# A change to a kernel

A Trainium2 kernel in raw Bass. Each change is traced through the code before it is run; then its result is given, and at the end why.

## The inputs

From the reference program:

~~~python
D_MODEL = 1024
BATCH = 1
SEQ = 512
DEPTH = 1
D_MIX = D_MODEL
ATTN_WIDTH = D_MIX // 2
SSM_WIDTH = D_MIX - ATTN_WIDTH
QK_NOPE_DIM = 128
QK_ROPE_DIM = 64
V_HEAD_DIM = 128
N_ATTN_HEADS = ATTN_WIDTH // V_HEAD_DIM
Q_RANK = D_MODEL // 4
KV_RANK = D_MODEL // 8
ROPE_THETA = 10000.0
Q_BLOCK = 128
SSM_GROUP_CH = 16
SSM_GROUPS = SSM_WIDTH // SSM_GROUP_CH
SSM_STATE = 64
DT_MIN = 1e-3
DT_MAX = 1e-1
EPS = 1e-6
SPLITS = (Q_RANK, KV_RANK, QK_ROPE_DIM, ATTN_WIDTH, SSM_WIDTH, SSM_WIDTH)
D_IN = sum(SPLITS)
DEPTH_2 = 2
HEAD_DIM = 64
N_NSA_HEADS = 8
N_NSA_KV = 2
NSA_GROUP = N_NSA_HEADS // N_NSA_KV
N_FOX_HEADS = 8
MIX_WIDTH = (N_NSA_HEADS + N_FOX_HEADS) * HEAD_DIM
N_BRANCH = 3
CMP_LEN = 32
CMP_STRIDE = 16
CMP_HIDDEN = 256
SEL_BLOCK = 64
SEL_TOPK = 16
WINDOW = 512
SEL_Q_BLOCK = 32
ROPE_THETA_2 = 500000.0
ROPE_DIMS = HEAD_DIM // 4
D_FF = 4 * D_MODEL
NORM_EPS = 1e-6
NEG_INF = -1e30
FORCED_SCORE = 1e4
NSA_Q_COLS = N_NSA_HEADS * HEAD_DIM
def setup_inputs(seed=0):
    out = dict(first_inputs(seed))
    for name, value in second_inputs(seed + 1).items():
        if name != "x":
            out[name + "_2"] = value
    return out
def setup_inputs(seed=0):
    import zlib
    import numpy as np
    out = dict(_drawn_inputs(seed))
    spreads = {}
    factors = {'s5_lam_re': 200.0,
     'b_glu': 8.0,
     'b_nsa_gate_2': 36.326,
     'cmp_pos_k_2': 8.0,
     'cmp_b1_k_2': 64.0,
     'cmp_b2_k_2': 200.0,
     'cmp_b1_v_2': 8.0,
     'cmp_b2_v_2': 6.528,
     's5_lam_im': 24.896,
     's5_log_dt': 26.168,
     's5_b_re': 34.376,
     's5_b_im': 34.432,
     's5_c_re': 34.008,
     's5_c_im': 34.472}
    for name, (base, spread) in spreads.items():
        noise = np.random.default_rng([zlib.crc32(name.encode()), seed]).standard_normal(out[name].shape)
        drawn = base * np.exp(spread * noise) if base else spread * noise
        out[name] = __import__('jax').numpy.asarray(drawn.astype(out[name].dtype))
    for name, factor in factors.items():
        out[name] = (out[name] * factor).astype(out[name].dtype)
    return out
~~~

## The kernel

This version passes the check below. Parts that the changes do not touch are left out, as marked.

~~~python
from contextlib import ExitStack
from collections import namedtuple
import numpy as np
import concourse.bass as bass
from concourse import mybir
F32 = mybir.dt.float32
F32R = mybir.dt.float32r
I32 = mybir.dt.int32
ALU = mybir.AluOpType
ACT = mybir.ActivationFunctionType
AX_X = mybir.AxisListType.X
P = 128
SEQ = 512
D = 1024
T = SEQ // P
# ... lines 16 to 19 left out
WIDE = 512
G, CH, ST = 32, 16, 64
L = 8
NC = SEQ // L
NQ, GQ = 4, 8
# ... lines 25 to 29 left out
NCMP = (SEQ - CMP_LEN) // CMP_STRIDE + 1
# ... lines 31 to 42 left out
J_OUT, J_MLP = NPJ, NPJ + KD
NSPLIT = J_MLP + 2 * NF
NU, NU2 = 96, 48
ROWS = 128
def rope_table_2():
    half = HD // 4 // 2
# ... lines 49 to 55 left out
def swap_matrix(block, half, sign=1.0):
# ... lines 57 to 62 left out
def constants():
# ... lines 64 to 73 left out
    col = np.zeros((P, 8), np.float32)
    col[:, 0] = np.tile(inv1, 4)
    col[:, 1] = np.tile(np.repeat([-1.0, 1.0], 32), 2)
# ... lines 77 to 89 left out
        self.slot = self.landed = 0
        self.free = []
ONE_SEMS = (
# ... lines 93 to 99 stand in the diff
    "m1ix_ps m1ix").split()
TWO_PI = 2 * np.pi
PI2_A = 6.28125
# ... lines 103 to 107 left out
DQ = 2 * GQ
NK = L + 1
# ... lines 110 to 124 left out
    for half in range(2):
        quad(f"wo{half}", [((0, 512), t_blocks(a["w_out"][0], (512 * half, 512 * half + 512)))], sem.out_ps, 6 + 2 * half)
def build(nc, a, out, first=True, second=True):
# ... lines 128 to 140 left out
    with ExitStack() as ctx:
        sem = namedtuple("Semaphores", names)(*[ctx.enter_context(nc.semaphore("s_" + n)) for n in names])
# ... lines 143 to 146 left out
        psum = ctx.enter_context(nc.psum_tensor("ps", [P, 8, 512], F32))
        ps = [psum[:, b, :] for b in range(8)]
        X = sb("X", T, D)
        at_HT = nc.sbuf_base
        HT = sb("HT", KD, SEQ)
        at_WR = nc.sbuf_base
        WR = sb("WR", NS, 1024)
        ident, swap2 = sb("ident", P), sb("swap2", P)
        tri, cos2, sin2 = sb("tri", SEQ), sb("cos2", SEQ), sb("sin2", SEQ)
        cmask, valid = sb("cmask", T, 32), sb("valid", T)
        rows, cols = sb("rows", P), sb("cols", ROWS)
# ... lines 158 to 170 left out
        BIGW = 28672
        at_BIG = nc.sbuf_base
        BIG = sb("BIG", BIGW)
# ... lines 174 to 176 left out
        def carve(at, *shape):
            n = int(np.prod(shape))
            assert at + n <= BIGW, (at, n)
            v = BIG[:, at:at + n]
            if len(shape) == 2:
                v = v.rearrange("p (a b) -> p a b", b=shape[1])
            if len(shape) == 3:
                v = v.rearrange("p (a b c) -> p a b c", b=shape[1], c=shape[2])
            return v
# ... lines 186 to 197 left out
        WH_FIRST = parts("WH_FIRST", at_BIG + 4 * 6144, 8, 1024)
        WH_LAST = parts("WH_LAST", at_BIG + 4 * (A0 + 3072), 4, 1024)
        WH_MLP = [parts(f"WH_MLP{i}", at_BIG + 4 * n, 1024) for i, n in enumerate((12288, 13312, 15360, 16384))]
        WH_N1 = parts("WH_N1", at_BIG + 4 * (A0 + 4608), 4, 2, 288)
        WH_OUT = parts("WH_OUT", at_BIG, 6, 1024)
        WH_OUT6, WH_OUT7 = parts("WH_OUT6", at_BIG + 4 * 14336, 1024), parts("WH_OUT7", at_BIG + 4 * 6144, 1024)
        HL_MIX = [carve(17408, KD, SEQ), parts("HL_MIX", at_BIG + 4 * 17408, KD, SEQ)]
# ... lines 205 to 214 left out
        R_NORM, R_B1, R_POS, R_B2K, R_BF = 19, 51, 59, 123, 125
# ... lines 216 to 299 left out
        def parts_of(l, j):
            name, i, width = split_of(j)
            u = by_name[f"{name}_{l}"]
            if j < NPJ:
                hi = WH_FIRST[:, j % 8, :] if j < 16 else WH_LAST[:, j % 4, :]
            elif j < J_MLP:
                hi = (*(WH_OUT[:, k, :] for k in range(6)), WH_OUT6[:], WH_OUT7[:])[j - J_OUT]
            else:
                hi = WH_MLP[j % 4][:]
# ... lines 309 to 312 left out
        def split_hi(act, l, j):
            u, hi, lo, whole = parts_of(l, j)
# ... lines 315 to 327 left out
            nc.scalar.activation(hi, whole, ACT.Copy).then_inc(sem.w_hi, 1)
        def split_lo(eng, l, j):
            u, hi, lo, whole = parts_of(l, j)
# ... lines 331 to 333 left out
            (nc.gpsimd if j < 4 else nc.vector).tensor_tensor(lo, whole, hi.bitcast(F32), ALU.subtract).then_inc(sem.w_lo, 1)
        def split(pe, l, j):
            pe.wait_ge(sem.w_lo, NSPLIT * l + j + 1)
            _, hi, lo, _ = parts_of(l, j)
# ... lines 338 to 342 left out
        def norm_square(act, v, t, ready):
# ... lines 344 to 348 left out
            nc.scalar.activation(junk if v else BIG[:, 6144:6144 + D], X[:, t, :], ACT.Square, accum_out=ss[:, t:t + 1]).then_inc(sem.sq, 1)
# ... lines 350 to 364 left out
        def norm_transpose(pe, v, t):
            pe.wait_ge(sem.xn, T * v + t + 1)
            for half in range(2):
                if v == 0 and t == 3 and half == 1:
                    pe.wait_ge(sem.cols_ready, 1)
# ... lines 370 to 373 left out
        def norm_evacuate_one(engine, queue, t, half):
            i = 2 * t + half
            queue.wait_ge(sem.xT, i + 1)
            for k in range(4):
                src = ps[norm_bank(0, t, half)][:, P * k:P * k + P].rearrange("p (c i) -> p i c", i=L)
                dst = HT[:, 4 * half + k, :].rearrange("p (i c) -> p i c", i=L)[:, :, t * (P // L):(t + 1) * (P // L)]
# ... lines 380 to 398 left out
        def norm_hi(act, v, low, t):
            for i in (2 * t, 2 * t + 1):
                hi, _, whole = norm_parts(low, i)
                act.wait_ge(sem.x_gained, 8 * (v - 1) + i + 1)
                nc.scalar.activation(hi, whole, ACT.Copy).then_inc(sem.x_hi, 1)
        def norm_lo(pool, v, low, t):
            for i in (2 * t, 2 * t + 1):
                hi, lo, whole = norm_parts(low, i)
                pool.wait_ge(sem.x_hi, 8 * (v - 1) + i + 1)
                nc.gpsimd.tensor_tensor(lo, whole, hi.bitcast(F32), ALU.subtract).then_inc(sem.hT, 1)
# ... lines 409 to 442 left out
        def post_add(dve, w, t):
            dve.wait_ge(sem.post_rstd, T * w + t + 1)
            dve.wait_ge(sem.post_y, 8 * w + order_of(w).index((t, 1)) + 1)
            nc.vector.scalar_tensor_tensor(X[:, t, :], Y[:, t, :], prstd[:, t:t + 1], X[:, t, :],
                                           ALU.mult, ALU.add).then_inc(sem.x_new, 1)
# ... lines 448 to 513 left out
        def dve_link(ins, eng=nc.vector):
            chains["dve"] += 1
            ins.then_inc(sem.dve_chain, 1)
            eng.wait_ge(sem.dve_chain, chains["dve"])
# ... lines 518 to 525 left out
        if first:
            GA, GS = carve(0, T, WIDE), carve(2048, T, WIDE)
            ZT = carve(4096, 4, SEQ)
            YP = carve(6144, T, WIDE)
            ZN = postg[:].rearrange("p (a n) -> p a n", a=2)
            UT = carve(9216, G, NC)
            W1 = carve(11264, DQ, P)
            M3 = carve(13312, DQ, NK * CH)
            U8 = BIG[0:NC, 11264:11264 + G * P].rearrange("p (g n) -> p g n", g=G)
            M1 = carve(15616, DQ, L * CH)
            KT = BIG[0:CH, 11264:11264 + GQ * 240].rearrange("p (g n) -> p g n", g=GQ)
# ... lines 537 to 550 stand in the diff
            PA = BIG[:, 19840:22144].rearrange("p (n g) -> p n g", g=DG)
            LDT = BIG[:, 28176:28240]
            CRE, CIM = BIG[:, 28240:28304], BIG[:, 28304:28368]
            DT_ = BIG[0:CH, 28368:28400]
            DK = BIG[0:CH, 28400:28528].rearrange("p (g n) -> p g n", g=GQ)
            DECAY = BIG[:, 28528:28592]
            zss, zms, zrs = BIG[:, 28592:28594], BIG[:, 28594:28596], BIG[:, 28596:28604].rearrange("p (t n) -> p t n", n=2)
            QN, KN = carve(8192, H1, SEQ), carve(10240, H1, SEQ)
            QR, V1 = carve(12288, 2, SEQ), carve(13312, T, WIDE)
            COS1, SIN1 = BIG[:, 15360:15872], BIG[:, 15872:16384]
# ... lines 561 to 569 left out
            col = sb("col", 8)
# ... lines 571 to 573 left out
        def one_params_dma(act):
# ... lines 575 to 579 left out
            for dst, n in ((col, "c_col"), (swap1, "c_swap1"), (turn, "c_turn")):
                act.dma_start(dst[:], a[n]).then_inc(sem.par_in, 16)
            act.dma_start(DROW, a["s5_d"][0].rearrange("(g h) -> g h", h=CH)).then_inc(sem.par_in, 16)
        def one_bc_dma(act, q):
            if q:
                act.wait_ge(sem.b_bar, q)
                act.wait_ge(sem.cT_ps, q)
            gs_ = slice(GQ * q, GQ * q + GQ)
            for d in range(2):
                re, im = (a[n][0, d, gs_].rearrange("g p h -> p g h") for n in ("s5_b_re", "s5_b_im"))
                for dst, parts in ((B1_, (re, im)), (B2_, (im, re))):
                    for o in range(2):
                        act.dma_start(dst[ST * o:ST * o + ST, GQ * d:GQ * d + GQ, :], parts[o]).then_inc(sem.bc_in, 16)
                re, im = (a[n][0, d, gs_].rearrange("g h p -> (g h) p") for n in ("s5_c_re", "s5_c_im"))
                for order, parts in enumerate(((re, im), (im, re))):
                    for o in range(2):
                        act.dma_start(CN[:, 2 * order + d, ST * o:ST * o + ST], parts[o]).then_inc(sem.bc_in, 16)
        N_BC, N_PAR = 16 * 2 * 8, 16 * 9
        def one_pe(pe):
# ... lines 599 to 604 left out
            nc.tensor.transpose(ps[6][0:CH, P:P + G], DROW, ident[0:G, 0:G]).then_inc(sem.par_ps, 1)
# ... lines 606 to 640 left out
            for b in range(4):
                for g in range(8):
                    last = nc.tensor.transpose(ps[b][:, NC * g:NC * g + NC], U8[:, 8 * b + g, :], ident[0:NC, 0:NC])
# ... lines 644 to 646 left out
            pe.wait_ge(sem.uT, 4)
            s5_pe_front(pe, 0, 0)
            gs(1, 0, 4)
# ... lines 650 to 658 stand in the diff
            gs(2)
            s5_pe_outputs(pe, 0)
# ... lines 661 to 674 stand in the diff
            za(0, 6, 8)
            za(1, 0, 6)
            s5_pe_outputs(pe, 1)
# ... lines 678 to 693 stand in the diff
            za(3, 3, 8)
            zT(2)
            ga(0, 0, 2)
            s5_pe_outputs(pe, 2)
# ... lines 698 to 719 stand in the diff
            attention_pe(pe)
            mix_pe(pe)
# ... lines 722 to 730 stand in the diff
            if q:
                pe.wait_ge(sem.st_sb, 2 * q)
            for b in (2 * d, 2 * d + 1):
                if d:
                    pe.wait_ge(sem.w1T, 4 * q + b - 1)
                for j in range(4):
                    last = nc.tensor.transpose(ps[b % 2][:, P * j:P * j + P], M1[:, 4 * b + j, :], ident[:])
                last.then_inc(sem.m1T_ps, 1)
        def s5_pe_minus_i(pe, q, r, d):
# ... lines 740 to 746 stand in the diff
            nc.tensor.matmul(ps[2 + d][:], turn[:], SA[:, GQ * d:GQ * d + GQ, :].rearrange("p g c -> p (g c)"),
                             start=True, stop=True).then_inc(sem.turn_ps, 1)
        def s5_pe_states(pe, q):
            for d in range(2):
                pe.wait_ge(sem.w1T, 4 * q + 3 + d)
                for g in range(GQ):
                    u = UT[:, GQ * q + g, :]
                    last = nc.tensor.matmul(ps[d][:, NC * g:NC * g + NC], W1[:, GQ * d + g, :], u[:, ::-1] if d else u,
                                            start=True, stop=True)
# ... lines 756 to 798 stand in the diff
                pe.wait_ge(sem.v1, m + 1)
                for k in range(4):
                    last = nc.tensor.transpose(ps[m][:, P * k:P * k + P], YG[:, m, P * k:P * k + P], ident[:])
# ... lines 802 to 809 left out
                    last = nc.tensor.matmul(ps[4 + m][:], GT_[:, k, P * m:P * m + P], wv[:, k, :], start=(k == 0), stop=(k == 3))
                last.then_inc(sem.glu_ps, 1)
        def latent_pe(pe):
# ... lines 813 to 825 stand in the diff
                last.then_inc(sem.rq_ps, 1)
            wk = arrived(pe, "ukv")
            for h in range(H1):
# ... lines 829 to 907 left out
        TT2 = nc.vector.tensor_tensor
# ... lines 909 to 925 left out
        def one_params(dve):
# ... lines 927 to 937 left out
            dve.wait_ge(sem.amp, NK)
# ... lines 939 to 982 left out
        def s5_phases(dve, q):
            pg = by_state(q)
            if q:
                dve.wait_ge(sem.m1, 2 * q + 2)
            nc.vector.memset(CC[:, :, 0:1], 1.0)
            dve_link(nc.vector.memset(SS_[:, :, 0:1], 0.0))
            for s in range(6):
                n = 2 ** s
                t = TMP[:, 0:DQ * n].rearrange("p (d g n) -> p d g n", d=2, n=n)
                t2 = TMP[:, 512:512 + DQ * n].rearrange("p (d g n) -> p d g n", d=2, n=n)
                wc, ws = pg(WP[:, 0, s, :], n), pg(WP[:, 1, s, :], n)
                cmul(four(CC)[:, :, :, n:2 * n], four(SS_)[:, :, :, n:2 * n], four(CC)[:, :, :, 0:n], four(SS_)[:, :, :, 0:n],
                     wc, ws, t, t2)
        def s5_weights(dve, q):
            pg = by_state(q)
# ... lines 998 to 1004 stand in the diff
            TT2(t, pg(CIM, CH), four(B2_), ALU.mult)
            TT2(four(BW), pg(CRE, CH), four(B2_), ALU.mult)
            dve_link(TT2(t2, pg(CIM, CH), four(B1_), ALU.mult))
            TT2(four(BB), four(BB), t, ALU.add)
            dve_link(TT2(four(BW), four(BW), t2, ALU.subtract))
            TS(BW.rearrange("p g n -> p (g n)"), BW.rearrange("p g n -> p (g n)"), col[:, 2:3], None, ALU.mult)\
                .then_inc(sem.b_bar, 1)
            dve.wait_ge(sem.b_bar, q + 1)
            if q:
                dve.wait_ge(sem.m1T_ps, 4 * q)
            for d in range(2):
                s5_inputs(q, d).then_inc(sem.m1, 1)
                dve.wait_ge(sem.m1, 2 * q + d + 1)
# ... lines 1018 to 1028 left out
        def s5_taps_basis(dve, q):
            dve.wait_ge(sem.uT_ps, 4)
            if q:
                dve.wait_ge(sem.y_ps, q)
            dve.wait_ge(sem.cT, q + 1)
            for d in range(2):
                s5_powers(q, d).then_inc(sem.m3, 1)
                dve.wait_ge(sem.m3, 2 * q + d + 1)
        def s5_powers(q, d):
            step = slice(0, NK) if d == 0 else slice(NK - 1, None, -1)
            b_ = slice(GQ * d, GQ * d + GQ)
            m = M3[:, b_, :].rearrange("p g (k n) -> p g k n", n=CH)
            t = TMP[:, 0:GQ * NK * CH].rearrange("p (g k n) -> p g k n", g=GQ, n=CH)
            ar, ai = (by_group(v, q, d)[:, :, step][:, :, :, None].to_broadcast([P, GQ, NK, CH]) for v in (AR, AI))
            c1, c2 = (v[:, d, :].rearrange("p (g n) -> p g n", g=GQ)[:, :, None, :].to_broadcast([P, GQ, NK, CH])
                      for v in (C1_, C2_))
            TT2(m, ar, c1, ALU.mult)
            dve_link(TT2(t, ai, c2, ALU.mult))
# ... lines 1047 to 1091 stand in the diff
            for t in range(T):
                norm_evacuate_one(nc.vector, dve, t, 0)
# ... lines 1094 to 1099 stand in the diff
            s5_taps_basis(dve, 0)
            for q in range(NQ):
                s5_main(dve, q)
                if q + 1 < NQ:
# ... lines 1104 to 1108 left out
            dve_link(nc.vector.tensor_copy(ANG[:, 1, :].rearrange("p (i c) -> p i c", i=L), POS.rearrange("p (c i) -> p i c", i=L)))
            dve_link(TS(ang, ANG[:, 1, :], col[:, 0:1], None, ALU.mult))
            reduce_angle(ang, ROT[:, 0, :], ROT[:, 1, :]).then_inc(sem.angle, 1)
            dve.wait_ge(sem.trig, 4)
            TS(SIN1, SIN1, col[:, 1:2], None, ALU.mult).then_inc(sem.angle, 1)
            dve.wait_ge(sem.angle, 2)
            for r in range(3):
# ... lines 1116 to 1120 left out
                TT2(raw, ROT[:, r % 2, :], ps[b][:], ALU.add).then_inc(sem.rope_done, 1)
# ... lines 1122 to 1124 left out
            for m in range(T):
# ... lines 1126 to 1128 left out
                TT2(GTMP[:, m % 2, :], ps[4 + m][:], BGLU, ALU.add).then_inc(sem.glu_x, 1)
# ... lines 1130 to 1167 left out
        def mix1_copy(dve, i, m, row, k0):
            dve.wait_ge(sem.m1ix_ps, i + 1)
            dst = HT[:, k0:k0 + 4, :].rearrange("p k (c i) -> p k i c", i=L)[:, :, 2 * m:2 * m + 2, :]
# ... lines 1171 to 1177 left out
        def one_act(act, post_gain):
# ... lines 1179 to 1186 left out
            for k in range(NK):
                nc.scalar.activation(EA[:, k, :], ER, ACT.Exp, scale=float(k)).then_inc(sem.amp, 1)
# ... lines 1189 to 1191 left out
            for m in range(T):
                act.wait_ge(sem.u_ps, m + 1)
                for i in range(2):
                    dst = U8[:, :, CH * (2 * m + i):CH * (2 * m + i) + CH]
                    last = nc.scalar.activation(dst, ps[m][NC * i:NC * i + NC, :].rearrange("p (g n) -> p g n", g=G), ACT.Copy)
                last.then_inc(sem.u_sb, 1)
            def turned_c(q):
# ... lines 1199 to 1206 stand in the diff
                    if q and b == 0:
                        act.wait_ge(sem.st_ps, 2 * q)
                        act.wait_ge(sem.toep, 128 * q)
                    nc.scalar.activation(W1[:, 4 * b:4 * b + 4, :], ps[b % 2][:].rearrange("p (g n) -> p g n", g=4), ACT.Copy)\
                        .then_inc(sem.w1T, 1)
            def states_out(q):
                for d in range(2):
# ... lines 1214 to 1225 stand in the diff
                    act.wait_ge(sem.y_ps, q)
                for i in range(L):
                    c = CH * (L - 1 - i)
# ... lines 1229 to 1235 stand in the diff
            def ga(m):
                act.wait_ge(sem.ga_ps, m + 1)
                nc.scalar.activation(GA[:, m, :], ps[6 + m % 2][:], ACT.Silu).then_inc(sem.ga, 1)
            def za(m):
# ... lines 1240 to 1252 left out
                nc.scalar.activation(z[:, 256:384], src[:, 256:384], ACT.Copy, scale=zrs[:, m, 1:2]).then_inc(sem.zn, 1)
            def zT(m):
                act.wait_ge(sem.znT_ps, m + 1)
                src = ps[6 + m % 2]
                for k in range(4):
                    last = nc.scalar.activation(ZT[:, k, P * m:P * m + P], src[:, P * k:P * k + P], ACT.Copy,
                                                scale=cols[:, R_QN + k:R_QN + k + 1] if k < 3 else 1.0)
                last.then_inc(sem.znT, 1)
            turned_c(0)
            for b in range(4):
                act.wait_ge(sem.uT_ps, b + 1)
                nc.scalar.activation(UT[:, 8 * b:8 * b + 8, :], ps[b][:].rearrange("p (g c) -> p g c", g=8), ACT.Copy).then_inc(sem.uT, 1)
            weights_turned(0, 0)
# ... lines 1266 to 1273 stand in the diff
            outputs(0)
# ... lines 1275 to 1299 stand in the diff
            outputs(2)
# ... lines 1301 to 1323 stand in the diff
                nc.scalar.activation(QN[:, h, :], ps[h][:], ACT.Copy, scale=-SCALE1).then_inc(sem.qn, 1)
            for r in range(2):
                act.wait_ge(sem.rq_ps, r + 1)
                nc.scalar.activation(QR[:, r, :], ps[4 + r][:], ACT.Copy, scale=-SCALE1).then_inc(sem.rq, 1)
# ... lines 1328 to 1330 left out
            for h in range(H1):
                act.wait_ge(sem.kn_ps, h + 1)
                nc.scalar.activation(KN[:, h, :], ps[h][:], ACT.Copy).then_inc(sem.kn, 1)
            for m in range(T):
                act.wait_ge(sem.v1_ps, m + 1)
                nc.scalar.activation(V1[:, m, :], ps[m][:], ACT.Copy).then_inc(sem.v1, 1)
# ... lines 1337 to 1632 left out
        def two_act(act, l, post_gain):
# ... lines 1634 to 1640 left out
            def evacuate(n):
# ... lines 1642 to 1657 left out
                else:
                    dst, scale = (fq, -SCALE2) if n < 20 else (fk, 1.0)
# ... lines 1660 to 1662 left out
            def gelu_hidden(i):
                act.wait_ge(sem.hid_ps, 2 * l + i + 1)
                for j in range(2):
                    bias = cols[:, R_B1 + 4 * i + 2 * l + j:R_B1 + 4 * i + 2 * l + j + 1]
                    src = ps[6 + i][:, 64 * j:64 * j + 2 * NCMP]
                    if i == 0:
                        dst = hidk[:, j, 0:2 * NCMP]
                    else:
                        dst = hidv[:, j, :, 0:NCMP]
                        src = src.rearrange("p (g n) -> p g n", g=KVG)
                    nc.scalar.activation(dst, src, ACT.Gelu_apprx_tanh, bias=bias).then_inc(sem.hid, 1)
# ... lines 1674 to 1681 left out
            nc.scalar.activation(gx[:], gx[:], ACT.Exp, scale=-1.0).then_inc(sem.gate_e, 1)
# ... lines 1683 to 1687 left out
            nc.scalar.activation(ffm[:], ffm[:], ACT.Exp, scale=-1.0).then_inc(sem.ff_part, 1)
# ... lines 1689 to 1715 left out
            for u in range(NU2 + 4):
# ... lines 1717 to 1723 left out
                if u < NU2:
                    w = P * (t_of(u) + 1)
                    for o in range(2):
# ... lines 1727 to 1730 left out
                        nc.scalar.activation(PR[u % 3][:, o, 0:w], s_bank(u, o)[:, 0:w], ACT.Exp, bias=mn[:, i:i + 1],
                                             scale=-1.0, accum_out=rs[:, 2 * u + o:2 * u + o + 1]).then_inc(sem.s_exp, 1)
# ... lines 1733 to 1777 left out
        def two_dve(dve, l):
# ... lines 1779 to 1782 left out
            def rotate(m):
# ... lines 1784 to 1786 left out
                if m < 2:
                    dst = (ksT, kwT)[m]
# ... lines 1789 to 1849 left out
            nc.vector.tensor_tensor_scan(ffc[:], ones[0:8, 0:1].to_broadcast([8, SEQ]), ffz[:], 0.0, ALU.mult, ALU.add).then_inc(sem.ff_cum, 1)
# ... lines 1851 to 1873 left out
            def masked_least(u, o):
# ... lines 1875 to 1878 left out
                nc.vector.tensor_tensor_reduce(s_bank(u, o)[:, 0:w], s_bank(u, o)[:, 0:w], tri[:, SEQ - w:SEQ], 1.0,
                                               3.0e38, ALU.add, ALU.min, mn[:, i:i + 1]).then_inc(sem.s_masked, 1)
# ... lines 1881 to 1891 left out
            def mixed_rows(group):
                dve.wait_ge(sem.o_ps, NU2 * l + last_unit(group) + 1)
                dst, src = HL_MIX[0][:, group, :], o_bank(group)[:]
                if group < NH // 2:
                    nc.vector.tensor_tensor(dst, src, CO[:, group, :], ALU.add).then_inc(sem.o_sb, 1)
                else:
                    nc.vector.tensor_copy(dst, src).then_inc(sem.o_sb, 1)
# ... lines 1899 to 1960 left out
        def two_pool(pool, l):
# ... lines 1962 to 2003 left out
            for f in range(NF):
# ... lines 2005 to 2010 left out
                nc.gpsimd.tensor_tensor(uT_lo[:, i, :], r, uT_hi[:, i, :].bitcast(F32), ALU.subtract).then_inc(sem.relu_sq, 1)
# ... lines 2012 to 2048 left out
                      (w2k[:, l, :, 0:HD], a["cmp_w2_k_2"][l].rearrange("(j p) d -> p j d", p=P)),
                      (w2k[:, l, :, HD:P], a["cmp_w2_k_2"][l].rearrange("(j p) d -> p j d", p=P)),
                      (w2v[:, l, :, :], a["cmp_w2_v_2"][l].rearrange("(j p) d -> p j d", p=P))]
        N_ROWS1, N_SMALL = 16 * len(vectors1), 16 * len(small)
        N_ROWS = N_ROWS1 + 16 * (len(vectors2) + 3)
        def turn_rows(pe):
            pe.wait_ge(sem.rows_in, N_ROWS)
            nc.tensor.transpose(ps[4][:, 0:ROWS], rows[:], ident[:]).then_inc(sem.cols_ps, 1)
        def copy_cols(dve):
            dve.wait_ge(sem.cols_ps, B1 + 1)
            nc.vector.tensor_copy(cols[:, R_NORM:ROWS], ps[4][:, R_NORM:ROWS]).then_inc(sem.cols_ready, 1)
            dve.wait_ge(sem.cols_ready, B1 + 1)
        def load_rows(queue, rows_, vectors):
            for r, src in vectors:
                k = src.shape[0] // P
                queue.dma_start(rows_[r:r + k, :], src.rearrange("(k p) -> k p", p=P)).then_inc(sem.rows_in, 16)
        def load_small(queue):
            queue.wait_ge(sem.rows_in, N_ROWS1)
            queue.wait_ge(sem.const_set, 6)
            load_rows(queue, rows, vectors2)
            for o in range(2):
                queue.dma_start(rows[R_B2K:R_B2K + DEPTH, HD * o:HD * o + HD], a["cmp_b2_k_2"][0:DEPTH, :]).then_inc(sem.rows_in, 16)
            queue.dma_start(rows[R_BF:R_BF + DEPTH, 0:8], a["b_forget_2"][0:DEPTH, :]).then_inc(sem.rows_in, 16)
            for dst, src in small:
                queue.dma_start(dst, src).then_inc(sem.small_in, 16)
        block = ctx.enter_context(nc.Block())
        @block.sync
        def _(sp):
# ... lines 2077 to 2080 left out
            for u in units:
# ... lines 2082 to 2091 left out
                for where, src in u.pieces:
                    dst = slots(u)
                    if where is not None:
                        width = 512 if u.slots == 4 else P
                    if where is not None and where[0] == "q":
                        _, c, h, n = where
                        dst = dst[:, c:c + h * n].rearrange("p (h n) -> p h n", h=h)
                    elif where is not None:
                        dst = dst.rearrange("p (k c) -> p k c", c=width)[:, 0:src.shape[1], where[0]:where[0] + where[1]]
                    elif len(src.shape) == 3:
                        dst = dst.rearrange("p (k c) -> p k c", c=src.shape[2])[:, 0:src.shape[1], :]
                    else:
                        dst = dst[:, 0:src.shape[1]]
                    sp.dma_start(dst, src).then_inc(wring[u.slot], 16)
            sp.wait_ge(sem.out_done, 16 * T)
        @block.gpsimd
        def _(pool):
            nc.gpsimd.memset(neghalf[:], -0.5).then_inc(sem.const_set, 1)
            nc.gpsimd.memset(rows[:], 0.0).then_inc(sem.const_set, 1)
# ... lines 2111 to 2117 left out
            if second:
                pool.wait_ge(sem.cols_ready, B1 + 1)
# ... lines 2120 to 2123 left out
        def _(act):
            act.dma_start(ident[:], a["c_ident"]).then_inc(sem.consts_in, 16)
# ... lines 2126 to 2132 left out
            if second:
                act.wait_ge(sem.cols_ready, B1 + 1)
# ... lines 2135 to 2142 left out
        def _(pe):
            pe.wait_ge(sem.consts_in, 16)
            pe.wait_ge(sem.const_set, 6)
            if first:
                pe.wait_ge(sem.rows_in, N_ROWS1)
                nc.tensor.transpose(ps[7][:, 0:R_NORM], rows1[:], ident[0:R_NORM, 0:R_NORM]).then_inc(sem.cols_ps, 1)
# ... lines 2149 to 2157 left out
        def _(dve):
            dve.wait_ge(sem.const_set, 6)
            if first:
                dve.wait_ge(sem.cols_ps, 1)
                nc.vector.tensor_copy(cols[:, 0:R_NORM], ps[7][:, 0:R_NORM]).then_inc(sem.cols_ready, 1)
                dve.wait_ge(sem.cols_ready, 1)
# ... lines 2164 to 2194 left out
~~~

## The check

Each version is built for the chip and then run in the instruction-level simulator with its race detector on. The run must end, and the outputs must be finite and agree with the reference within bounds. A version can fail by a data race, a semaphore race, a deadlock, NaN or inf, wrong values, a read of memory that it has not written, or a refusal by the build. The simulator fills memory that was never written with NaN and refuses most reads of bytes that still belong to an earlier tile. The race detector takes semaphore waits and drains, with what follows from them, as order. Queue order serves between TensorE's matmuls and transposes, except in the row-tile case below; on another engine it does not order a compute instruction's write after an earlier compute instruction's read, whatever the distance. It also counts as data races, when nothing orders them, two engines on one PSUM bank and 32-partition quadrant, reads included; two matmuls from different row tiles of one tiling mode into one bank and quadrant; and two Pool instructions in which different Q7 cores both read or both write the same 16 partitions, the cores being counted from each operand's start partition. A wait on an engine's compute instruction covers its earlier compute instructions. Most reads of SBUF or PSUM bytes last written under another tensor's name are refused, padding included.

## Change 1, to the kernel above

~~~diff
--- before.py
+++ after.py
@@ -93,7 +93,7 @@
     "par_in par_ps par dt_e par_exp amp "
     "u_ps u_sb uT_ps uT gs_ps gs za_ps za_sq za_rstd zn znT_ps znT ga_ps ga "
     "pos_in angle trig rope_ps rope_done "
-    "bc_in cT_ps cT b_bar m1 m1T_ps w1T m3 tap_ps tap_sb taps toep st_ps st_sb turn_ps turned state y_ps y_sb yT_ps yp "
+    "bc_in cT_ps cT b_bar m1 m1T_ps w1T m3 tap_ps tap_sb taps toep st_ps st_sb turn_ps turned state y_ps yp "
     "ge geT_ps geT glu_ps glu_x glu_s glu_y mixer_sq mixer_rstd ssm_o "
     "qn_ps qn rq_ps rq kn_ps kn v1_ps v1 "
     "a_s_ps a_min a_exp a_pT_ps a_pT a_o_ps a_o at_o "
@@ -537,14 +537,13 @@
             TMP = BIG[:, 17664:17664 + 1152]
             TT = carve(18816, GQ, P)
             CC, SS_ = carve(19840, DQ, NC), carve(20864, DQ, NC)
-            SA, SV = carve(21888, DQ, NC), carve(22912, DQ, NC)
-            B1_, B2_ = carve(23936, DQ, CH), carve(24192, DQ, CH)
-            BB, BW = carve(24448, DQ, CH), carve(24704, DQ, CH)
-            C1_, C2_ = carve(24960, 2, P), carve(25216, 2, P)
+            SA, SV = carve(21888, DQ, NC), carve(22912, DQ, NC + 1)
+            B1_, B2_ = carve(23952, DQ, CH), carve(24208, DQ, CH)
+            BB, BW = carve(24464, DQ, CH), carve(24720, DQ, CH)
+            C1_, C2_ = carve(27904, 2, P), carve(25216, 2, P)
             CN = carve(25472, 4, P)
             AR, AI = carve(25984, NK, DG), carve(26560, NK, DG)
             WP = BIG[:, 27136:27136 + 2 * 6 * DG].rearrange("p (a n g) -> p a n g", a=2, n=6)
-            YS = BIG[:, 8192:8192 + 512]
             TMP_P = BIG[:, 8704:8704 + 512]
             LAM = BIG[0:DG, 27904:28160].rearrange("p (a n) -> p a n", a=2)
             DROW = BIG[0:G, 28160:28176]
@@ -650,9 +649,8 @@
             s5_pe_front(pe, 0, 1)
             gs(1, 4, 6)
             s5_pe_states(pe, 0)
-            s5_pe_taps(pe, 0, 0)
+            s5_pe_taps(pe, 0)
             gs(1, 6, 7)
-            s5_pe_taps(pe, 0, 1)
             gs(1, 7, 8)
             s5_pe_minus_i(pe, 0, 1, 0)
             s5_pe_minus_i(pe, 0, 1, 1)
@@ -661,14 +659,12 @@
             s5_pe_front(pe, 1, 0)
             s5_pe_c(pe, 1)
             s5_pe_front(pe, 1, 1)
-            s5_pe_turn(pe, 0)
             gs(3, 0, 2)
             s5_pe_states(pe, 1)
             gs(3, 2, 8)
             za(0, 0, 4)
-            s5_pe_taps(pe, 1, 0)
+            s5_pe_taps(pe, 1)
             za(0, 4, 5)
-            s5_pe_taps(pe, 1, 1)
             za(0, 5, 6)
             s5_pe_minus_i(pe, 1, 1, 0)
             s5_pe_minus_i(pe, 1, 1, 1)
@@ -678,16 +674,14 @@
             s5_pe_front(pe, 2, 0)
             s5_pe_c(pe, 2)
             s5_pe_front(pe, 2, 1)
-            s5_pe_turn(pe, 1)
             za(1, 6, 8)
             zT(0)
             s5_pe_states(pe, 2)
             za(2)
             zT(1)
             za(3, 0, 1)
-            s5_pe_taps(pe, 2, 0)
+            s5_pe_taps(pe, 2)
             za(3, 1, 2)
-            s5_pe_taps(pe, 2, 1)
             za(3, 2, 3)
             s5_pe_minus_i(pe, 2, 1, 0)
             s5_pe_minus_i(pe, 2, 1, 1)
@@ -698,22 +692,19 @@
             s5_pe_front(pe, 3, 0)
             s5_pe_c(pe, 3)
             s5_pe_front(pe, 3, 1)
-            s5_pe_turn(pe, 2)
             ga(0, 2, 4)
             zT(3)
             s5_pe_states(pe, 3)
             ga(0, 4, 8)
             ga(1, 0, 6)
-            s5_pe_taps(pe, 3, 0)
+            s5_pe_taps(pe, 3)
             ga(1, 6, 7)
-            s5_pe_taps(pe, 3, 1)
             ga(1, 7, 8)
             s5_pe_minus_i(pe, 3, 1, 0)
             s5_pe_minus_i(pe, 3, 1, 1)
             ga(2)
             s5_pe_outputs(pe, 3)
             ga(3, 0, 2)
-            s5_pe_turn(pe, 3)
             ga(3, 2, 8)
             latent_pe(pe)
             glu_pe(pe)
@@ -722,9 +713,9 @@
         def s5_pe_c(pe, q):
             pe.wait_ge(sem.bc_in, N_BC * (q + 1))
             if q:
-                pe.wait_ge(sem.y_sb, q)
+                pe.wait_ge(sem.tap_sb, q)
             for j in range(4):
-                last = nc.tensor.transpose(ps[5][:, P * j:P * j + P], CN[:, j, :], ident[:])
+                last = nc.tensor.transpose(ps[4][:, P * j:P * j + P], CN[:, j, :], ident[:])
             last.then_inc(sem.cT_ps, 1)
         def s5_pe_front(pe, q, d):
             pe.wait_ge(sem.m1, 2 * q + d + 1)
@@ -740,7 +731,7 @@
             if r == 0:
                 pe.wait_ge(sem.st_sb, 2 * q + d + 1)
                 if q:
-                    pe.wait_ge(sem.yp, 2 * q)
+                    pe.wait_ge(sem.turned, 4 * q)
             else:
                 pe.wait_ge(sem.state, 3 * q + d + 1)
                 pe.wait_ge(sem.turned, 4 * q + d + 1)
@@ -756,43 +747,43 @@
                 last.then_inc(sem.st_ps, 1)
             for d in range(2):
                 s5_pe_minus_i(pe, q, 0, d)
-        def s5_pe_taps(pe, q, b):
-            if b == 0:
-                pe.wait_ge(sem.m3, 2 * q + 2)
-                pe.wait_ge(sem.cT, q + 1)
-                pe.wait_ge(sem.b_bar, q + 1)
-                if q:
-                    pe.wait_ge(sem.yp, 2 * q)
-                    pe.wait_ge(sem.y_sb, q)
-            else:
-                pe.wait_ge(sem.tap_sb, 2 * q + 1)
-            for j in range(4):
-                g = 4 * b + j
-                lo = ps[4][0:CH, P * j:P * j + P]
-                nc.tensor.matmul(lo, BB[:, GQ + g, :], M3[:, GQ + g, CH:NK * CH], start=True, stop=True)
-                nc.tensor.matmul(lo[:, P - CH:P], BB[:, g, :], M3[:, g, 0:CH], start=False, stop=True,
-                                 skip_group_check=True)
-                last = nc.tensor.matmul(ps[5][0:CH, 112 * j:112 * j + 112], BB[:, g, :], M3[:, g, CH:L * CH],
-                                        start=True, stop=True)
+        def s5_pe_taps(pe, q):
+            pe.wait_ge(sem.m3, 2 * q + 2)
+            pe.wait_ge(sem.cT, q + 1)
+            pe.wait_ge(sem.b_bar, q + 1)
+            for b in range(2):
+                for part in range(3):
+                    for j in range(4):
+                        g = 4 * b + j
+                        rows = slice(32 * j, 32 * j + CH)
+                        lo, hi = ps[4][rows, 240 * b:240 * b + P], ps[4][rows, 240 * b + P:240 * b + 240]
+                        if part == 0:
+                            last = nc.tensor.matmul(lo, BB[:, GQ + g, :], M3[:, GQ + g, CH:NK * CH], start=True, stop=True)
+                        elif part == 1:
+                            last = nc.tensor.matmul(lo[:, P - CH:P], BB[:, g, :], M3[:, g, 0:CH], start=False, stop=True,
+                                                    skip_group_check=True)
+                        else:
+                            last = nc.tensor.matmul(hi, BB[:, g, :], M3[:, g, CH:L * CH], start=True, stop=True)
             last.then_inc(sem.tap_ps, 1)
         def s5_pe_outputs(pe, q):
             pe.wait_ge(sem.toep, 128 * (q + 1))
             pe.wait_ge(sem.state, 3 * q + 3)
-            for g in range(GQ):
-                y = ps[5][:, NC * g:NC * g + NC]
-                nc.tensor.matmul(y, TT[:, g, :], UT[:, GQ * q + g, :], start=True, stop=True)
-                nc.tensor.matmul(y[:, 1:NC], M3[:, g, CH:NK * CH], SV[:, g, 0:NC - 1], start=False, stop=True,
-                                 skip_group_check=True)
-                last = nc.tensor.matmul(y[:, 0:NC - 1], M3[:, GQ + g, 0:L * CH], SV[:, GQ + g, 0:NC - 1][:, ::-1],
-                                        start=False, stop=True, skip_group_check=True)
+            if q:
+                pe.wait_ge(sem.yp, q)
+            for j in range(GQ // 2):
+                for part in range(3):
+                    for i in range(2):
+                        g = 2 * j + i
+                        y = ps[5][NC * i:NC * i + NC, P * j:P * j + P]
+                        if part == 0:
+                            last = nc.tensor.matmul(y, UT[:, GQ * q + g, :], TT[:, g, :], start=True, stop=True)
+                        elif part == 1:
+                            last = nc.tensor.matmul(y, SV[:, g, 0:NC], M3[:, g, CH:NK * CH], start=False, stop=True,
+                                                    skip_group_check=True)
+                        else:
+                            last = nc.tensor.matmul(y, SV[:, GQ + g, 1:NC + 1], M3[:, GQ + g, 0:L * CH], start=False, stop=True,
+                                                    skip_group_check=True)
             last.then_inc(sem.y_ps, 1)
-        def s5_pe_turn(pe, q):
-            pe.wait_ge(sem.y_sb, q + 1)
-            for b in range(2):
-                for j in range(4):
-                    g = 4 * b + j
-                    last = nc.tensor.transpose(ps[4 - 2 * b][0:NC, P * j:P * j + P], YS[:, NC * g:NC * g + NC], ident[:])
-                last.then_inc(sem.yT_ps, 1)
         def glu_pe(pe):
             pe.wait_ge(sem.ge, 1)
             for m in range(T):
@@ -813,13 +804,13 @@
             wq = arrived(pe, "uq")
             pe.wait_ge(sem.turned, 4 * NQ)
             for h in range(H1):
-                if h == 2:
-                    pe.wait_ge(sem.yp, 2 * NQ)
                 for k in range(2):
                     last = nc.tensor.matmul(ps[h][:], wq[:, 768 * k + P * h:768 * k + P * h + P], ZT[:, k, :],
                                             start=(k == 0), stop=(k == 1))
                 last.then_inc(sem.qn_ps, 1)
             for r in range(2):
+                if r == 1:
+                    pe.wait_ge(sem.yp, NQ)
                 for k in range(2):
                     c = 768 * k + 512 + P * r
                     last = nc.tensor.matmul(ps[4 + r][:], wq[:, c:c + P], ZT[:, k, :], start=(k == 0), stop=(k == 1))
@@ -998,7 +989,7 @@
             dve.wait_ge(sem.bc_in, N_BC * (q + 1))
             if q:
                 dve.wait_ge(sem.state, 3 * q)
-                dve.wait_ge(sem.tap_ps, 2 * q)
+                dve.wait_ge(sem.tap_ps, q)
             t = TMP[:, 0:DQ * CH].rearrange("p (d g n) -> p d g n", d=2, n=CH)
             t2 = TMP[:, 512:512 + DQ * CH].rearrange("p (d g n) -> p d g n", d=2, n=CH)
             TT2(four(BB), pg(CRE, CH), four(B1_), ALU.mult)
@@ -1047,45 +1038,41 @@
             return TT2(M3[:, b_, :].rearrange("p g n -> p (g n)"), M3[:, b_, :].rearrange("p g n -> p (g n)"),
                        TMP[:, 0:GQ * NK * CH], ALU.add)
         def s5_main(dve, q):
-            flat = lambda v, d: v[:, GQ * d:GQ * d + GQ, :].rearrange("p g c -> p (g c)")
+            of = lambda v, d: v[:, GQ * d:GQ * d + GQ, :]
+            states = lambda d: SV[:, GQ * d:GQ * d + GQ, 1 - d:NC + 1 - d]
+            rotated = lambda d: states(d)[:, :, ::-1] if d else states(d)
+            turned = lambda d: ps[2 + d][:].rearrange("p (g c) -> p g c", g=GQ)
             def turn_back(d):
                 dve.wait_ge(sem.st_sb, 2 * q + d + 1)
-                TT2(flat(SV, d), flat(CC, d), flat(SA, d), ALU.mult)
+                TT2(states(d), of(CC, d), of(SA, d), ALU.mult)
                 dve.wait_ge(sem.turn_ps, 4 * q + d + 1)
-                dve_link(TT2(ps[2 + d][:], ps[2 + d][:], flat(SS_, d), ALU.mult))
-                TT2(flat(SV, d), flat(SV, d), ps[2 + d][:], ALU.add).then_inc(sem.turned, 1)
+                dve_link(TT2(turned(d), turned(d), of(SS_, d), ALU.mult))
+                TT2(states(d), states(d), turned(d), ALU.add).then_inc(sem.turned, 1)
                 dve.wait_ge(sem.turned, 4 * q + d + 1)
             def scans(d):
                 for g in range(GQ):
                     dg = G * d + GQ * q + g
                     last = nc.vector.tensor_tensor_scan(SA[:, GQ * d + g, :], DECAY[:, dg:dg + 1].to_broadcast([P, NC]),
-                                                        SV[:, GQ * d + g, :], 0.0, ALU.mult, ALU.add)
+                                                        SV[:, GQ * d + g, 1 - d:NC + 1 - d], 0.0, ALU.mult, ALU.add)
                 last.then_inc(sem.state, 1)
+            if q:
+                dve.wait_ge(sem.y_ps, q)
             turn_back(0)
             scans(0)
             dve_link(TT2(DK, ident[0:CH, None, 0:CH].to_broadcast([CH, GQ, CH]),
                          DT_[:, GQ * q:GQ * q + GQ, None].to_broadcast([CH, GQ, CH]), ALU.mult))
             turn_back(1)
             scans(1)
-            dve.wait_ge(sem.tap_sb, 2 * q + 2)
+            dve.wait_ge(sem.tap_sb, q + 1)
             TT2(KT[:, :, P - CH:P], KT[:, :, P - CH:P], DK, ALU.add).then_inc(sem.taps, 1)
             for d in range(2):
                 dve.wait_ge(sem.state, 3 * q + d + 1)
                 dve.wait_ge(sem.turn_ps, 4 * q + d + 3)
-                TT2(flat(SV, d), flat(CC, d), flat(SA, d), ALU.mult)
-                dve_link(TT2(ps[2 + d][:], ps[2 + d][:], flat(SS_, d), ALU.mult))
-                TT2(flat(SV, d), flat(SV, d), ps[2 + d][:], ALU.subtract).then_inc(sem.turned, 1)
+                TT2(rotated(d), of(CC, d), of(SA, d), ALU.mult)
+                dve_link(TT2(turned(d), turned(d), of(SS_, d), ALU.mult))
+                TT2(rotated(d), rotated(d), turned(d), ALU.subtract).then_inc(sem.turned, 1)
                 dve.wait_ge(sem.turned, 4 * q + d + 3)
             nc.vector.tensor_copy(DK[:, 0, 0:1], DK[:, 0, 0:1]).then_inc(sem.state, 1)
-        def s5_outputs(act, q):
-            for b in range(2):
-                act.wait_ge(sem.yT_ps, 2 * q + b + 1)
-                src = ps[4 - 2 * b][0:NC, :].rearrange("p (g m i n) -> p i m g n", g=4, m=T, i=2)
-                for i in range(2):
-                    c = CH * (GQ * q + 4 * b)
-                    dst = YP[NC * i:NC * i + NC, :, c:c + 4 * CH].rearrange("p m (g n) -> p m g n", g=4)
-                    last = nc.scalar.activation(dst, src[:, i, :, :, :], ACT.Copy)
-                last.then_inc(sem.yp, 1)
         def one_dve(dve):
             norm_scale(dve, 0, 0)
             norm_scale(dve, 0, 1)
@@ -1094,6 +1081,8 @@
                 if t + 2 < T:
                     norm_scale(dve, 0, t + 2)
             one_params(dve)
+            nc.vector.memset(SV[:, 0:GQ, 0:1], 0.0)
+            nc.vector.memset(SV[:, GQ:DQ, NC:NC + 1], 0.0)
             s5_phases(dve, 0)
             s5_weights(dve, 0)
             copy_cols(dve)
@@ -1199,8 +1188,8 @@
                 act.wait_ge(sem.cT_ps, q + 1)
                 if q:
                     act.wait_ge(sem.m3, 2 * q)
-                nc.scalar.activation(C1_.rearrange("p a n -> p (a n)"), ps[5][:, 0:256], ACT.Copy, scale=col[:, 3:4])
-                nc.scalar.activation(C2_.rearrange("p a n -> p (a n)"), ps[5][:, 256:512], ACT.Copy, scale=-1.0).then_inc(sem.cT, 1)
+                nc.scalar.activation(C1_.rearrange("p a n -> p (a n)"), ps[4][:, 0:256], ACT.Copy, scale=col[:, 3:4])
+                nc.scalar.activation(C2_.rearrange("p a n -> p (a n)"), ps[4][:, 256:512], ACT.Copy, scale=-1.0).then_inc(sem.cT, 1)
             def weights_turned(q, d):
                 for b in (2 * d, 2 * d + 1):
                     act.wait_ge(sem.m1T_ps, 4 * q + b + 1)
@@ -1214,12 +1203,12 @@
                     act.wait_ge(sem.st_ps, 2 * q + d + 1)
                     nc.scalar.activation(SA[:, GQ * d:GQ * d + GQ, :], ps[d][:].rearrange("p (g c) -> p g c", g=GQ), ACT.Copy)\
                         .then_inc(sem.st_sb, 1)
-            def taps_out(q, b):
-                act.wait_ge(sem.tap_ps, 2 * q + b + 1)
-                r = slice(4 * b, 4 * b + 4)
-                nc.scalar.activation(KT[:, r, 0:P], ps[4][0:CH, :].rearrange("p (g n) -> p g n", g=4), ACT.Copy)
-                nc.scalar.activation(KT[:, r, P:P + 112], ps[5][0:CH, 0:448].rearrange("p (g n) -> p g n", g=4), ACT.Copy)\
-                    .then_inc(sem.tap_sb, 1)
+            def taps_out(q):
+                act.wait_ge(sem.tap_ps, q + 1)
+                for j in range(4):
+                    last = nc.scalar.activation(KT.rearrange("p (b j) n -> p j b n", j=4)[:, j, :, :],
+                                                ps[4][32 * j:32 * j + CH, 0:480].rearrange("p (b n) -> p b n", b=2), ACT.Copy)
+                last.then_inc(sem.tap_sb, 1)
             def toeplitz(q):
                 act.wait_ge(sem.taps, q + 1)
                 if q:
@@ -1229,7 +1218,13 @@
                     act.dma_start(TT[CH * i:CH * i + CH, :, :], KT[:, :, c:c + P]).then_inc(sem.toep, 16)
             def outputs(q):
                 act.wait_ge(sem.y_ps, q + 1)
-                nc.scalar.activation(YS, ps[5][:], ACT.Copy).then_inc(sem.y_sb, 1)
+                for i in range(2):
+                    for half in range(2):
+                        src = ps[5][NC * half:NC * half + NC, :].rearrange("p (j m i n) -> p i m j n", j=4, m=T, i=2)
+                        c = CH * GQ * q
+                        dst = YP[NC * i:NC * i + NC, :, c:c + CH * GQ].rearrange("p m (j h n) -> p h m j n", j=4, h=2)
+                        last = nc.scalar.activation(dst[:, half, :, :, :], src[:, i, :, :, :], ACT.Copy)
+                last.then_inc(sem.yp, 1)
             def gs(m):
                 act.wait_ge(sem.gs_ps, m + 1)
                 nc.scalar.activation(GS[:, m, :], ps[6 + m % 2][:], ACT.Silu).then_inc(sem.gs, 1)
@@ -1266,8 +1261,7 @@
             gs(0)
             weights_turned(0, 1)
             states_out(0)
-            taps_out(0, 0)
-            taps_out(0, 1)
+            taps_out(0)
             gs(1)
             toeplitz(0)
             gs(2)
@@ -1275,25 +1269,21 @@
             weights_turned(1, 0)
             turned_c(1)
             weights_turned(1, 1)
-            s5_outputs(act, 0)
             states_out(1)
             gs(3)
-            taps_out(1, 0)
-            taps_out(1, 1)
+            taps_out(1)
             toeplitz(1)
             za(0)
             outputs(1)
             weights_turned(2, 0)
             turned_c(2)
             weights_turned(2, 1)
-            s5_outputs(act, 1)
             za(1)
             zT(0)
             states_out(2)
             za(2)
             zT(1)
-            taps_out(2, 0)
-            taps_out(2, 1)
+            taps_out(2)
             toeplitz(2)
             za(3)
             zT(2)
@@ -1301,23 +1291,20 @@
             weights_turned(3, 0)
             turned_c(3)
             weights_turned(3, 1)
-            s5_outputs(act, 2)
             zT(3)
             states_out(3)
             ga(0)
             post_gain(0, a["post_norm_g"])
-            taps_out(3, 0)
-            taps_out(3, 1)
+            taps_out(3)
             toeplitz(3)
             ga(1)
             ga(2)
             outputs(3)
-            s5_outputs(act, 3)
             ga(3)
             act.wait_ge(sem.state, 3 * NQ)
             act.dma_start(POS, a["positions"].to_broadcast([P, SEQ])).then_inc(sem.pos_in, 16)
             act.dma_start(BGLU, a["b_glu"].to_broadcast([P, WIDE])).then_inc(sem.pos_in, 16)
-            act.wait_ge(sem.yp, 2 * NQ)
+            act.wait_ge(sem.yp, NQ)
             nc.scalar.activation(YG, YP, ACT.Gelu_apprx_tanh).then_inc(sem.ge, 1)
             for h in range(H1):
                 act.wait_ge(sem.qn_ps, h + 1)
~~~

### Trace

1. Hunks in order.
- Semaphore list: `y_sb` and `yT_ps` go.
- Carves: SV gets NC+1 = 65 columns; B1_, B2_, BB and BW move by 16; C1_ moves to 27904; YS goes.
- `one_pe`: the `s5_pe_turn` calls go and taps becomes one call per q.
- `s5_pe_c`: bank 5 becomes bank 4, and its wait becomes `tap_sb >= q`.
- `s5_pe_minus_i`: `yp` becomes `turned >= 4q`.
- Taps: all in bank 4, group j at partitions 32j. Outputs: bank 5, transposed form, with a `yp >= q` wait.
- `latent_pe`: the `yp` wait moves to r = 1 and counts NQ.
- `s5_weights`: `tap_ps >= q`. `s5_main`: padded and time-ordered SV, plus a `y_ps >= q` wait.
- `one_dve`: two memsets of the SV pads.
- `one_act`: cT from bank 4, new `taps_out` and `outputs`, `yp` once per q.

2. Carves.
- SV is 22912 + 16*65 = 23952, where B1_ starts. B2_ is at 24208, BB at 24464, BW at 24720..24976. C2_ at 25216 is clear.
- C1_ at 27904..28160 lies after WP (27136 + 768 = 27904) and before DROW, but on LAM. Is LAM still needed when C1_ is written?
- `turned_c(0)` waits `cT_ps >= 1`. Matmuls and transposes complete in program order, so parameter transposes earlier in the queue have read LAM by then. Their exact lines are left out; the name and use of `par_ps` fit this.

3. SV indexing.
- `states(0)` is SV[1:65], so lhsT `SV[:, g, 0:NC]` gives column c the state c-1. Column 0 is the zeroed pad.
- For d = 1, `states(1)` is SV[0:64], and the scan reads that same range.
- `rotated(1)` stores reversed index s at position 63-s. Output column c reads SV[c+1], which is old index 62-c. The old code added `SV[0:NC-1][::-1]`, element 62-c, to column c, so they agree. Column 63 reads pad 64.
- The memsets precede every state increment on VectorE, and outputs wait `state >= 3q+3`. The values hold.

4. SV hazards.
- The final rewrite follows `state >= 3q+d+1`, which covers the scans' reads.
- The next round's `turn_back` follows `y_ps >= q`, which covers TensorE's reads of SV.
- Inside a pair, `dve_link` waits on the second operation and so covers the first. Each operation has at most one PSUM input. No hazard is left.

5. Taps accumulation.
- For quadrant j and b = 0, the order is lo with start, add on lo[112:128], then hi at 128..240 with start. The second start clears bits, not data, and lo is complete by then.
- For b = 1, lo is 240..368 and hi is 368..480, inside 512 columns.
- The four j lie in different quadrants, each with M = 16 starting at 0/32/64/96. These are column tiles, which may share a bank.
- `taps_out` reads [16, 2, 240] from partition 32j and writes KT group 4b+j. The shapes agree.

6. Outputs accumulation.
- lhsT is [128, 64] and rhs [128, 128]; the product lands at partitions 64i, columns 128j.
- For each j, parts 0, 1 and 2 finish before the next j's start clears the bank's bits, and the two i use separate quadrants.
- `outputs` splits 512 as j4 m4 i2 n16 and writes group 2j+half into YP. That matches g = 2j+i.

7. Semaphore counts.
- q = 0: `tap_ps` 1, `tap_sb` 1, `taps` 1, `toep` 128, `y_ps` 1, `yp` 1.
- q = 2: `s5_pe_c` waits `tap_sb >= 2`, outputs wait `yp >= 2`, weights wait `tap_ps >= 2`; each is raised earlier on its own engine.
- q = 3: `latent_pe` and the gelu wait `yp >= 4`, the last value.
- TensorE reaches taps(q) before outputs(q), and ScalarE issues `taps_out(q)` before `toeplitz(q)`. No cycle appears.

8. The removed `yp`/`y_sb` waits guarded banks 2, 4 and 5.
- In the rounds, bank 2 now has only the rotation product, and `turned >= 4q` covers VectorE's reads.
- Bank 5 between rounds is covered by `yp >= q`.
- Bank 4 between rounds is covered by `tap_sb >= q`; inside a round, taps wait `cT >= q+1`.

9. Does bank 4 have another user in round 0? `turn_rows` does `nc.tensor.transpose(ps[4][:, 0:ROWS], rows[:], ident[:])`, and `copy_cols` reads `ps[4][:, R_NORM:ROWS]` on VectorE. Its call on TensorE is left out, but its place can be bounded.
- VectorE runs `copy_cols` before `s5_taps_basis(dve, 0)`, which raises `m3`.
- `s5_pe_taps(pe, 0)` waits `m3 >= 2`. So `turn_rows` must precede that call or the kernel hangs.
- From `pe.wait_ge(sem.uT, 4)` to that call everything is printed, and `turn_rows` is not there. It therefore precedes the `uT` wait.
- `s5_pe_c(pe, 0)` also precedes that wait: ScalarE needs `cT_ps >= 1` in `turned_c(0)` before it issues the `uT` copies.

10. Take both orders.
- `s5_pe_c(0)` first: `turn_rows` then overwrites columns 0..127 of bank 4. ScalarE still has to read `ps[4][:, 0:256]` in `turned_c(0)`. `turn_rows` waits only on `rows_in`. `cT` is first waited on in taps, and `uT` comes later in the queue.
- `turn_rows` first: `s5_pe_c(0)` overwrites all of bank 4 while `copy_cols` may not have read columns 51..127. `s5_pe_c` waits only on `bc_in` when q = 0. `copy_cols` follows `s5_weights(dve, 0)`, and its signals are `cols_ready` 2 and then `m3`; neither is waited on in the printed path.
- Before the change cT was in bank 5, and bank 4's next write was taps(0), behind `m3`. The old code needed no wait here.

11. Could `u_sb` order it? ScalarE raises `u_sb` before `turned_c(0)`, so it does not cover that read. Only an explicit wait in the left-out lines could. The Trainium skill's PSUM page says that engines touching one bank and quadrant must be guarded by semaphores, and TensorE's own order does not hold back a reader on ScalarE or VectorE.

12. Weighing. State indexing, accumulation flags, shapes and counts all close. The remaining fault is bank 4 in round 0, shared by the row transpose and the C transposes: on either placement a TensorE write and another engine's read lack a printed order. The forecast is a data race reported there, tempered by the hidden call sites.

Verdict before the run: it fails with a data race (chance of passing: 40 in 100).

### Result

The version failed with a data race.

~~~text
PsumBankConflict: PSUM bank conflict (core 0): Activation READ(ps) and the earlier PE WRITE(ps) both use PSUM bank 4, partitions 0-31, and nothing orders them: the earlier instruction is PE instruction #73 and engine Activation is only synchronized with PE instructions through #72.
Prior Instruction I-4167 :  PE Matmult wait:S[s_rows_in]>=320 out=[dt.float32@ps_set+2048:[[4096, 128], [1, 128]]] in=[dt.float32@ident_set:[[128, 128], [1, 128]], dt.float32@rows_set:[[128, 128], [1, 128]]] start_tensor_calc=True stop_tensor_calc=True is_transpose=True tile_size=(128, 128) tile_position=(0, 0)  update:S[s_cols_ps]++1
Current Instruction I-1830 : ACT Activation wait:S[s_cT_ps]>=1 out=[dt.float32@BIG_set+27904:[[28672, 128], [1, 256]]] in=[dt.float32@ps_set+2048:[[4096, 128], [1, 256]], 0, dt.float32@col_set+3:[[8, 128], [1, 1]], 0] func=ActivationFunctionType.Copy 
~~~

## Trying a fix

Steps 9 and 10 found this fault. The message shows the first order of step 10: instruction #73, waiting on `s_rows_in`, is `turn_rows` writing bank 4, and Activation I-1830 is the first `turned_c(0)` read, synchronized only through #72. A repair must keep these two uses in separate banks.

~~~diff
--- before.py
+++ after.py
@@ -2041,8 +2041,8 @@
         def turn_rows(pe):
             pe.wait_ge(sem.rows_in, N_ROWS)
-            nc.tensor.transpose(ps[4][:, 0:ROWS], rows[:], ident[:]).then_inc(sem.cols_ps, 1)
+            nc.tensor.transpose(ps[5 if first else 4][:, 0:ROWS], rows[:], ident[:]).then_inc(sem.cols_ps, 1)
         def copy_cols(dve):
             dve.wait_ge(sem.cols_ps, B1 + 1)
-            nc.vector.tensor_copy(cols[:, R_NORM:ROWS], ps[4][:, R_NORM:ROWS]).then_inc(sem.cols_ready, 1)
+            nc.vector.tensor_copy(cols[:, R_NORM:ROWS], ps[5 if first else 4][:, R_NORM:ROWS]).then_inc(sem.cols_ready, 1)
             dve.wait_ge(sem.cols_ready, B1 + 1)
         def load_rows(queue, rows_, vectors):
~~~

Bank 5 is the bank that the C transposes left, so the swap needs no new wait and cannot deadlock. Its next printed write, `s5_pe_outputs(pe, 0)`, follows taps, whose `m3 >= 2` wait covers `copy_cols` on VectorE. Earlier users of bank 5 were already ordered before the old C transposes. With `first` false, bank 4 stays. The remaining risk is a left-out user of either bank, or a second fault in the new state, taps or output forms. Chance of passing: 77 in 100.

The patched version passed the check.

The run confirms that the bank swap clears the conflict and passes (not run on a chip). It cures the fault, adds no wait and gives up nothing of the change. "A repair must keep these two uses in separate banks" is too strong: a wait on `cT` before the row transpose would order that pair too. The forecast's "Earlier users of bank 5 were already ordered" rests on left-out lines. The branch for `first` false was not shown to run.

## Why change 1 failed

The deciding rule comes from the Trainium skill's PSUM page and the check: a TensorE write and a ScalarE read of one bank and quadrant need a semaphore between them. Before the change the row transpose and C used separate banks, so neither needed a wait on the other's reader. That page reports wrong reads and an error status on trn2 when such accesses coincide, so a chip could be harmed too (not run).

The trace in hindsight. The forecast was right. Steps 9 and 10 decided it: the `m3` wait bounds the hidden `turn_rows` call, and both possible placements leave a bank 4 read unordered. The message settles which placement holds, the first of step 10, and closes the doubt in step 11.

One detail of step 10 is wrong: `R_NORM` is 19 (51 is `R_B1`), so `copy_cols` reads columns 19..127, not 51..127. The slip does not affect the verdict.

Step 2's claim that LAM had already been read rests on left-out lines. The patched version keeps the SV, tap and output layouts examined in steps 3 to 8, and its run raises nothing against them.

To carry over. When a change moves a PSUM product to another bank, list every other user of that bank, one-off setup transposes included, and check that a wait orders each TensorE write against the other engines' reads and writes in the same quadrants there. A wait that sat on the bank's old next writer does not protect a newcomer that the queue reaches before that wait.
